# First weight block of layer 0 prepared in two halves, with its low part moved to the vector engine, and related schedule adjustments

A Trainium2 kernel in raw Bass, reviewed for correctness before it was run.

## The reference

~~~python
import jax, jax.numpy as jnp
from jax import lax
import numpy as np
D_MODEL = 1024
BATCH = 1
SEQ = 512
DEPTH = 2
N_MEM = 256
EPS = 1e-6
D_MIX = D_MODEL
MLA_HEADS = 8
MLA_NOPE = 64
MLA_ROPE = 32
MLA_V = 64
Q_LORA = 256
KV_LORA = 128
ROPE_THETA = 10000.0
Q_BLOCK = 128
MLA_WIDTH = MLA_HEADS * MLA_V
SG_HEADS = 8
SG_WIDTH = D_MIX - MLA_WIDTH
SG_HEAD_DIM = SG_WIDTH // SG_HEADS
CHUNK = 128
MEM_HEADS = 4
MEM_HEAD_DIM = D_MODEL // MEM_HEADS
D_FF = 2816
CONV_W = 3
IN_COLS = Q_LORA + KV_LORA + MLA_ROPE + 2 * SG_WIDTH
kernel_name = "hybrid_mla_gmlp_memory_convffn_encoder"
def rmsnorm(x, g):
    xf = x.astype(jnp.float32)
    y = xf * lax.rsqrt(jnp.mean(xf * xf, axis=-1, keepdims=True) + EPS)
    return (y * g.astype(jnp.float32)).astype(x.dtype)
def layernorm(x, g, b):
    xf = x.astype(jnp.float32)
    mu = jnp.mean(xf, axis=-1, keepdims=True)
    xc = xf - mu
    var = jnp.mean(xc * xc, axis=-1, keepdims=True)
    y = xc * lax.rsqrt(var + EPS) * g.astype(jnp.float32) + b.astype(jnp.float32)
    return y.astype(x.dtype)
def rope_tables(positions):
    half = MLA_ROPE // 2
    inv_freq = ROPE_THETA ** (-jnp.arange(half, dtype=jnp.float32) / half)
    ang = positions.astype(jnp.float32)[..., None] * inv_freq
    return jnp.cos(ang), jnp.sin(ang)
def apply_rope(x, cos, sin):
    x1, x2 = jnp.split(x, 2, axis=-1)
    c = cos.astype(x.dtype)
    s = sin.astype(x.dtype)
    return jnp.concatenate([x1 * c - x2 * s, x2 * c + x1 * s], axis=-1)
def mla_mixer(h_q, h_kv, k_pe, cos, sin, q_norm_g, w_uq, kv_norm_g, w_ukv):
    B, S, _ = h_q.shape
    q = (rmsnorm(h_q, q_norm_g) @ w_uq).reshape(B, S, MLA_HEADS, MLA_NOPE + MLA_ROPE)
    q_nope = q[..., :MLA_NOPE]
    q_pe = apply_rope(q[..., MLA_NOPE:], cos[:, :, None, :], sin[:, :, None, :])
    kv = (rmsnorm(h_kv, kv_norm_g) @ w_ukv).reshape(B, S, MLA_HEADS, MLA_NOPE + MLA_V)
    k_nope = kv[..., :MLA_NOPE]
    v = kv[..., MLA_NOPE:]
    k_pe = apply_rope(k_pe, cos, sin)
    scale = (MLA_NOPE + MLA_ROPE) ** -0.5
    nb = S // Q_BLOCK
    qn_blk = q_nope.reshape(B, nb, Q_BLOCK, MLA_HEADS, MLA_NOPE).transpose(1, 0, 2, 3, 4)
    qp_blk = q_pe.reshape(B, nb, Q_BLOCK, MLA_HEADS, MLA_ROPE).transpose(1, 0, 2, 3, 4)
    def attend(blk):
        qn, qp = blk
        s = (jnp.einsum('bqhd,bkhd->bhqk', qn, k_nope)
             + jnp.einsum('bqhr,bkr->bhqk', qp, k_pe))
        p = jax.nn.softmax(s.astype(jnp.float32) * scale, axis=-1).astype(v.dtype)
        return jnp.einsum('bhqk,bkhd->bqhd', p, v)
    o = lax.map(attend, (qn_blk, qp_blk))
    return o.transpose(1, 0, 2, 3, 4).reshape(B, S, MLA_WIDTH)
def spatial_gating_mixer(h_sg, ln_g, ln_b, w_s, b_s):
    B, S, _ = h_sg.shape
    z = jax.nn.gelu(h_sg)
    u, v = z[..., :SG_WIDTH], z[..., SG_WIDTH:]
    v = layernorm(v, ln_g, ln_b)
    nc = S // CHUNK
    v = v.reshape(B, nc, CHUNK, SG_HEADS, SG_HEAD_DIM)
    mixed = (jnp.einsum('hij,bcjhd->bcihd', w_s, v)
             + b_s.T[None, None, :, :, None])
    return u * mixed.reshape(B, S, SG_WIDTH)
def memory_attention(h, mem_h, w_mq, w_mkv, w_mo):
    B, S, _ = h.shape
    q = (h @ w_mq).reshape(B, S, MEM_HEADS, MEM_HEAD_DIM)
    kv = (mem_h @ w_mkv).reshape(B, -1, 2, MEM_HEADS, MEM_HEAD_DIM)
    k, v = kv[:, :, 0], kv[:, :, 1]
    s = jnp.einsum('bqhd,bmhd->bhqm', q, k).astype(jnp.float32) * (MEM_HEAD_DIM ** -0.5)
    p = jax.nn.softmax(s, axis=-1).astype(v.dtype)
    o = jnp.einsum('bhqm,bmhd->bqhd', p, v).reshape(B, S, D_MODEL)
    return o @ w_mo
def conv_ffn(h, w_up, conv_w, conv_b, w_down):
    S = h.shape[1]
    a = h @ w_up
    pad = CONV_W // 2
    ap = jnp.pad(a, ((0, 0), (pad, pad), (0, 0)))
    a = sum(ap[:, k:k + S] * conv_w[k] for k in range(CONV_W)) + conv_b
    g, up = jnp.split(a, 2, axis=-1)
    return (jax.nn.silu(g) * up) @ w_down
def setup_inputs(seed: int = 0) -> dict:
    key = jax.random.key(seed)
    ks = jax.random.split(key, 32)
    def nrm(k, shape, scale):
        return jax.random.normal(k, shape, jnp.float32) * scale
    def gain(k, shape):
        return 1.0 + 0.02 * jax.random.normal(k, shape, jnp.float32)
    L = DEPTH
    x = nrm(ks[0], (BATCH, SEQ, D_MODEL), 1.0)
    mem = nrm(ks[1], (BATCH, N_MEM, D_MODEL), 1.0)
    positions = (jnp.arange(SEQ, dtype=jnp.int32)[None, :]
                 + jax.random.randint(ks[2], (BATCH, 1), 0, 4096, dtype=jnp.int32))
    return {
        "x": x,
        "mem": mem,
        "positions": positions,
        "norm_mix_g": gain(ks[3], (L, D_MODEL)),
        "w_in": nrm(ks[4], (L, D_MODEL, IN_COLS), D_MODEL ** -0.5),
        "q_norm_g": gain(ks[5], (L, Q_LORA)),
        "w_uq": nrm(ks[6], (L, Q_LORA, MLA_HEADS * (MLA_NOPE + MLA_ROPE)), Q_LORA ** -0.5),
        "kv_norm_g": gain(ks[7], (L, KV_LORA)),
        "w_ukv": nrm(ks[8], (L, KV_LORA, MLA_HEADS * (MLA_NOPE + MLA_V)), KV_LORA ** -0.5),
        "sg_ln_g": gain(ks[9], (L, SG_WIDTH)),
        "sg_ln_b": nrm(ks[10], (L, SG_WIDTH), 0.02),
        "sg_w_s": nrm(ks[11], (L, SG_HEADS, CHUNK, CHUNK), 0.5 * CHUNK ** -0.5),
        "sg_b_s": gain(ks[12], (L, SG_HEADS, CHUNK)),
        "out_norm_mla_g": gain(ks[13], (L, MLA_WIDTH)),
        "out_norm_sg_g": gain(ks[14], (L, SG_WIDTH)),
        "w_out": nrm(ks[15], (L, D_MIX, D_MODEL), D_MIX ** -0.5),
        "norm_mem_g": gain(ks[16], (L, D_MODEL)),
        "mem_norm_g": gain(ks[17], (L, D_MODEL)),
        "w_mq": nrm(ks[18], (L, D_MODEL, D_MODEL), D_MODEL ** -0.5),
        "w_mkv": nrm(ks[19], (L, D_MODEL, 2 * D_MODEL), D_MODEL ** -0.5),
        "w_mo": nrm(ks[20], (L, D_MODEL, D_MODEL), D_MODEL ** -0.5),
        "norm_ffn_g": gain(ks[21], (L, D_MODEL)),
        "w_up": nrm(ks[22], (L, D_MODEL, 2 * D_FF), D_MODEL ** -0.5),
        "conv_w": nrm(ks[23], (L, CONV_W, 2 * D_FF), CONV_W ** -0.5),
        "conv_b": nrm(ks[24], (L, 2 * D_FF), 0.02),
        "w_down": nrm(ks[25], (L, D_FF, D_MODEL), D_FF ** -0.5),
        "final_norm_g": gain(ks[26], (D_MODEL,)),
    }
def reference(x, mem, positions, norm_mix_g, w_in, q_norm_g, w_uq, kv_norm_g, w_ukv,
              sg_ln_g, sg_ln_b, sg_w_s, sg_b_s, out_norm_mla_g, out_norm_sg_g, w_out,
              norm_mem_g, mem_norm_g, w_mq, w_mkv, w_mo, norm_ffn_g, w_up, conv_w,
              conv_b, w_down, final_norm_g):
    cos, sin = rope_tables(positions)
    c1 = Q_LORA
    c2 = c1 + KV_LORA
    c3 = c2 + MLA_ROPE
    for l in range(DEPTH):
        h = rmsnorm(x, norm_mix_g[l])
        proj = h @ w_in[l]
        h_q, h_kv, k_pe, h_sg = proj[..., :c1], proj[..., c1:c2], proj[..., c2:c3], proj[..., c3:]
        o_mla = mla_mixer(h_q, h_kv, k_pe, cos, sin, q_norm_g[l], w_uq[l], kv_norm_g[l], w_ukv[l])
        o_sg = spatial_gating_mixer(h_sg, sg_ln_g[l], sg_ln_b[l], sg_w_s[l], sg_b_s[l])
        o = jnp.concatenate([rmsnorm(o_mla, out_norm_mla_g[l]),
                             rmsnorm(o_sg, out_norm_sg_g[l])], axis=-1)
        x = x + o @ w_out[l]
        h = rmsnorm(x, norm_mem_g[l])
        m = rmsnorm(mem, mem_norm_g[l])
        x = x + memory_attention(h, m, w_mq[l], w_mkv[l], w_mo[l])
        h = rmsnorm(x, norm_ffn_g[l])
        x = x + conv_ffn(h, w_up[l], conv_w[l], conv_b[l], w_down[l])
    return rmsnorm(x, final_norm_g)
_drawn_inputs = setup_inputs
def setup_inputs(seed=0):
    import zlib
    import numpy as np
    out = dict(_drawn_inputs(seed))
    spreads = {}
    factors = {'q_norm_g': 5.062,
     'sg_ln_g': 8.0,
     'sg_ln_b': 8.0,
     'sg_b_s': 4.974,
     'out_norm_mla_g': 3.748,
     'out_norm_sg_g': 3.893,
     'norm_mem_g': 8.0,
     'mem_norm_g': 8.0,
     'norm_ffn_g': 3.752,
     'conv_b': 3.656,
     'final_norm_g': 2.814}
    for name, (base, spread) in spreads.items():
        noise = np.random.default_rng([zlib.crc32(name.encode()), seed]).standard_normal(out[name].shape)
        drawn = base * np.exp(spread * noise) if base else spread * noise
        out[name] = __import__('jax').numpy.asarray(drawn.astype(out[name].dtype))
    for name, factor in factors.items():
        out[name] = (out[name] * factor).astype(out[name].dtype)
    return out
~~~

## The kernel before

This version passed the check below.

Parts that the change does not touch are left out, as marked.

~~~python
import numpy as np
from contextlib import ExitStack
import concourse.bass as bass
from concourse import mybir
F32 = mybir.dt.float32
F32R = mybir.dt.float32r
I32 = mybir.dt.int32
ALU = mybir.AluOpType
ACT = mybir.ActivationFunctionType
AXX = mybir.AxisListType.X
P = 128
DEPTH, SEQ, D, N_MEM = 2, 512, 1024, 256
KD = D // P
TT = SEQ // P
EPS = 1e-6
HEADS, NOPE, ROPE, VD = 8, 64, 32, 64
QK = NOPE + ROPE
Q_LORA, KV_LORA = 256, 128
SG, SG_HEADS, SG_HD = 512, 8, 64
MEM_HEADS, MEM_HD = 4, 256
MT = N_MEM // P
D_FF = 2816
FT = D_FF // P
SCALE = float(QK) ** -0.5
MEM_SCALE = float(MEM_HD) ** -0.5
BLK = 1024
RAW, SPLIT = 4, 4
AHEAD = 3
B_LAT = 0
B_U = B_LAT + 4
B_WV = B_U + 4
B_V = B_WV + 2
B_HEAD = (B_WV + 1, B_V + 4, B_V + 5, B_V + 7)
B_WS = B_V + 6
B_OUT = B_V + 8
B_MK = B_OUT + 8
B_MV = B_MK + 8
B_MQ = B_MV + 8
B_MO = B_MQ + 8
B_UP = (B_MO + 8, B_MO + 8 + 24 + 12)
B_DN = (B_UP[0] + 24, B_UP[1] + 20)
GROUPS = (6, 5)
EARLY = 2
WARM = 16
BLOCKS = B_DN[1] + 10
assert BLOCKS % SPLIT == 0 and BLOCKS % RAW == 0
MIX, NQ, NKV, MLA, MTOK, MEM, FFN = range(7)
NORM_TILES = (8, 2, 1, 4, 8, 8, 8)
NORM_DIM = (D, Q_LORA, KV_LORA, HEADS * VD, D, D, D)
NORM_COLS = (SEQ, SEQ, SEQ, SEQ, N_MEM, SEQ, SEQ)
N_NORMS = len(NORM_TILES)
WIDE = {m: i for i, m in enumerate((MIX, NKV, NQ, MLA, MTOK, FFN))}
TOK = {m: i for i, m in enumerate((MIX, MEM))}
TILE0 = tuple(sum(NORM_TILES[:m]) for m in range(N_NORMS + 1))
ADD0 = tuple(sum(n - 1 for n in NORM_TILES[:m]) for m in range(N_NORMS + 1))
Y_TILES = tuple(0 if m in (MIX, NQ, MEM, FFN) else n for m, n in enumerate(NORM_TILES))
Y0 = tuple(sum(Y_TILES[:m]) for m in range(N_NORMS + 1))
G_MIX, G_Q, G_KV, G_MLA, G_SG, G_MTOK, G_MEM, G_FFN = 0, 8, 10, 11, 15, 19, 27, 35
C_BS = 43
C_W0, C_W1, C_W2, C_B = 51, 95, 139, 183
NPAR = 227
GAIN = (G_MIX, G_Q, G_KV, G_MLA, G_MTOK, G_MEM, G_FFN)
TWO_PI = 2 * np.pi
PI_A = 6.28125
PI_B = float(np.float32(np.round((TWO_PI - PI_A) * 2 ** 20) / 2 ** 20))
PI_C = float(np.float32(TWO_PI - PI_A - PI_B))
ROUND = 1.5 * 2.0 ** 23
PI_IN = 3.1415925
MIX_STEPS = ((3, 3), (4, 1), (4, 3), (5, 1))
GATED_STEPS = ((5, 2), (5, 3), (6, 0), (6, 1))
SCALED_STEPS = ((6, 2), (6, 3), (7, 0))
SQUARE_STEPS = ((4, 3), (5, 3), (7, 2))
ADD_STEPS = ((6, 1), (7, 3))
STAT_STEPS = ((0, 1), (0, 2), (0, 3), (1, 0))
NORM_STEPS = ((1, 1), (1, 3), (2, 1), (3, 1))
SPLIT_STEPS = ((1, 2), (2, 0), (2, 2), (3, 2))
class Signal:
    def __init__(self, ctx, nc, name, per_layer, start=0):
        self.sem = ctx.enter_context(nc.semaphore(name))
# ... lines 80 to 82 left out
def encoder_program(nc, blocks_d, xT_d, memT_d, pos_d, par_d, ln_d, fin_d, freq_d, out_d):
    with ExitStack() as ctx:
        def sb(name, shape, dt=F32):
            return ctx.enter_context(nc.sbuf_tensor(name, shape, dt))
# ... lines 87 to 131 left out
        acc_o, sq_o = work[:, 14, :], work[:, 15:17, :]
        conv = work[:, 0:8, :]
        lin = work[:, 14:18, :]
        bn = small[:, 0:24].rearrange("p (a b) -> p a b", a=4)
        mv = small[:, 24:32].rearrange("p (a b) -> p a b", a=4)
        sm_v, sm_r, sm_t = small[:, 32:36], small[:, 36:40], small[:, 40:44]
        mx, nmx, sums, rin = small[:, 44:48], small[:, 48:52], small[:, 52:56], small[:, 56:60]
        low_score = small[:, 64:68]
        rs_tok = small[:, 60:64]
        rsum = work[0:64, 11, :]
        hsum, hrec = small[:, 80:88], small[:, 88:96]
        ms, nms = small[:, 72:76], small[:, 76:80]
        ps = [ctx.enter_context(nc.psum_tensor(f"ps{i}", [P, SEQ], F32)) for i in range(8)]
        BM, BO = (0, 1, 2, 3), (4, 6, 7, 5)
        BA, BB = (0, 1, 2, 3), (4, 5, 6, 7)
        raw_in = [sig(f"raw_in{i}", 16 * BLOCKS // RAW) for i in range(RAW)]
        hi_done = sig("hi_done", BLOCKS)
        lo_done = sig("lo_done", BLOCKS)
        used = sig("used", BLOCKS, SPLIT)
        x_in = [ctx.enter_context(nc.semaphore(f"x_in{i}")) for i in range(KD // 2)]
        const_in = ctx.enter_context(nc.semaphore("const_in"))
        gain_in = [ctx.enter_context(nc.semaphore(f"gain_in{i}")) for i in range(2)]
        const_done = ctx.enter_context(nc.semaphore("const_done"))
        trig_dve = ctx.enter_context(nc.semaphore("trig_dve"))
        trig_act = ctx.enter_context(nc.semaphore("trig_act"))
        out_done = ctx.enter_context(nc.semaphore("out_done"))
        stored = ctx.enter_context(nc.semaphore("stored"))
        par_in = sig("par_in", 16)
        ln_in = sig("ln_in", 16)
        mem_in = sig("mem_in", 16)
        x_ready = sig("x_ready", 32, 8)
        down_mm = sig("down_mm", 3)
        sq_done = sig("sq_done", TILE0[-1])
        add_done = sig("add_done", ADD0[-1])
        ssq_done = sig("ssq_done", len(WIDE))
        nv_done = sig("nv_done", len(WIDE))
        ln_done = sig("ln_done", len(WIDE))
# ... lines 169 to 238 left out
        dve_passed = ctx.enter_context(nc.semaphore("dve_passed"))
        pe_passed = ctx.enter_context(nc.semaphore("pe_passed"))
        N_STEP = 77
# ... lines 242 to 248 left out
        def _(sp):
            sp.dma_start(mix_g[:, 0:KD], par_d[0, :, G_MIX:G_MIX + KD]).then_inc(gain_in[0], 16)
            for n in range(RAW):
                sp.dma_start(x[:, 2 * n:2 * n + 2, :], xT_d[:, 2 * n:2 * n + 2, :]).then_inc(x_in[n], 16)
                sp.dma_start(raw[:, n, :], blocks_d[n]).then_inc(raw_in[n].sem, 16)
            with sp.Fori(0, DEPTH * BLOCKS // RAW - 1) as i:
                for r in range(RAW):
                    sp.wait_ge(lo_done.sem, i * RAW + (r + 1))
                    sp.dma_start(raw[:, r, :],
                                 blocks_d[bass.ds(i * RAW + (r + RAW), 1), :, :].rearrange("a p n -> (a p) n"))\
                        .then_inc(raw_in[r].sem, 16)
            for t in range(KD):
                sp.wait_ge(out_done, t + 1)
                sp.dma_start(out_d[:, t, :], conv[:, t, :]).then_inc(stored, 16)
            sp.wait_ge(stored, 16 * KD)
        @block.gpsimd
        def _(gp):
# ... lines 266 to 276 left out
            def layer(l):
                def need(s, n):
                    gp.wait_ge(s.sem, s.at(l, n))
                def low(b, i=0, step=0):
                    gp.wait_ge(hi_done.sem, l * BLOCKS + i * step + (b + 1))
                    gp.tensor_tensor(w_lo[:, b % SPLIT, :], raw[:, b % RAW, :], w_hi[:, b % SPLIT, :].bitcast(F32),
                                     ALU.subtract).then_inc(lo_done.sem, 1)
                def lows(b0, n):
                    with gp.Fori(0, n // SPLIT) as i:
                        for r in range(SPLIT):
                            low(b0 + r, i, SPLIT)
                    for r in range(n // SPLIT * SPLIT, n):
                        low(b0 + r)
                def query_low(h):
                    need(qh_done, h + 1)
                    gp.tensor_tensor(q_lo[:, h % 2, :], qf[:, h % 2, :], q_hi[:, h % 2, :].bitcast(F32),
                                     ALU.subtract).then_inc(ql_done.sem, 1)
                def gate_low(t):
                    need(svh_done, t + 1)
                    gp.tensor_tensor(sv_lo[:, t, :], vt[:, t, :], sv_hi[:, t, :].bitcast(F32), ALU.subtract)\
                        .then_inc(svl_done.sem, 1)
                lows(0, B_V + AHEAD)
                for h in range(2):
                    query_low(h)
                for b in range(B_V + AHEAD, B_V + 7):
                    low(b)
                for h in range(HEADS):
                    if h % 2 == 1:
                        low(B_V + 7 + h // 2)
                    if h + 2 < HEADS:
                        query_low(h + 2)
                        if h in (2, 3):
                            gate_low(2 * h - 4)
                            gate_low(2 * h - 3)
                lows(B_OUT + 3, B_MO + AHEAD - (B_OUT + 3))
                def mprobs(i):
                    need(mrecip_done, i + 1)
                    gp.tensor_tensor(em[:, i % 4, :], em[:, i % 4, :],
                                     rin[:, i % 4:i % 4 + 1].to_broadcast([P, N_MEM]), ALU.mult)\
                        .then_inc(mprob_done.sem, 1)
# ... lines 317 to 322 left out
        def _(act):
# ... lines 324 to 326 left out
            for n in range(1, DEPTH):
                act.dma_start(mix_g[:, KD * n:KD * n + KD], par_d[n, :, G_MIX:G_MIX + KD]).then_inc(gain_in[1], 16)
            act.dma_start(mix_g[:, KD * DEPTH:KD * DEPTH + KD], fin_d).then_inc(gain_in[1], 16)
            def hi(l, m, t, x_tiles, later=0):
                act.wait_ge(x_ready.sem, x_ready.at(l, x_tiles))
                g = mix_g[:, bass.ds(l * KD + (later * KD + t), 1)] if m == MIX \
                    else par[:, GAIN[m] + t:GAIN[m] + t + 1]
                act.activation(h_hi[:, t, :], x[:, t, :], ACT.Copy, scale=g).then_inc(nhi_done.sem, 1)
            def square(l, m, t, later=0):
                if t == 1 and m > 0:
                    act.wait_ge(nlo_done.sem, nlo_done.at(l, TILE0[m]))
                if t >= 3:
                    act.wait_ge(add_done.sem, add_done.at(l, ADD0[m] + t - 2, later))
                act.activation(acc if t == 0 else sq[:, (t - 1) % 2, :], x[:, t, :], ACT.Square)\
                    .then_inc(sq_done.sem, 1)
            def hi_and_square(l, m, t, x_tiles, later=0):
                hi(l, m, t, x_tiles, later)
                square(l, m, t, later)
            act.wait_ge(gain_in[0], 16)
            def layer(l):
                def need(s, n):
                    act.wait_ge(s.sem, s.at(l, n))
                def split(b, i=0, step=0):
                    r = b % RAW
                    act.wait_ge(raw_in[r].sem,
                                l * (16 * BLOCKS // RAW) + i * (16 * step // RAW) + 16 * (b // RAW + 1))
                    act.wait_ge(used.sem,
                                l * BLOCKS + i * step + (b + 1))
                    act.activation(w_hi[:, b % SPLIT, :], raw[:, r, :], ACT.Copy).then_inc(hi_done.sem, 1)
                def ahead(b, i=0, step=0):
                    if b + AHEAD < BLOCKS:
                        split(b + AHEAD, i, step)
                def block_used(b):
                    need(used, b + 1)
                def squares(m, src, ready, acc_t=acc):
                    n = NORM_COLS[m]
                    for t in range(NORM_TILES[m]):
                        ready(t)
                        if t == 1 and m > 0:
                            need(nlo_done, TILE0[m])
                        if t >= 3:
                            need(add_done, ADD0[m] + t - 2)
                        dst = acc_t if t == 0 else sq[:, (t - 1) % 2, :]
                        act.activation(dst[:, 0:n], src(t), ACT.Square).then_inc(sq_done.sem, 1)
                def root(m, v=nv, r=r0):
                    n = NORM_COLS[m]
                    need(nv_done, WIDE[m] + 1)
                    act.activation(r[:, 0:n], v[:, 0:n], ACT.Ln).then_inc(ln_done.sem, 1)
                    need(ln_done, WIDE[m] + 1)
                    act.activation(r[:, 0:n], r[:, 0:n], ACT.Exp, scale=-0.5).then_inc(r0_done.sem, 1)
                def his(m, dst, blocks={}):
                    n = NORM_COLS[m]
                    for t in range(NORM_TILES[m]):
                        if t in blocks:
                            ahead(blocks[t])
                        need(y_done, Y0[m] + t + 1)
                        act.activation(dst(t), sq[:, t % 2, 0:n], ACT.Copy,
                                       scale=par[:, GAIN[m] + t:GAIN[m] + t + 1]).then_inc(nhi_done.sem, 1)
                def small_root(i):
                    need(s_v, i + 1)
                    act.activation(sm_r, sm_v, ACT.Ln).then_inc(s_ln.sem, 1)
                    need(s_ln, i + 1)
                    act.activation(sm_r, sm_r, ACT.Exp, scale=-0.5).then_inc(s_r0.sem, 1)
                act.dma_start(par[:, :], par_d[bass.ds(l, 1), :, :].rearrange("a p n -> (a p) n"))\
                    .then_inc(par_in.sem, 16)
                if l == 0:
                    for t in range(KD):
                        hi(0, MIX, t, t + 1 - 8)
                        if t % 2 == 0 and t < 2 * RAW:
                            split(t // 2)
                        if t == 1:
                            square(0, MIX, 0)
                        if t >= 1:
                            square(0, MIX, t)
                    act.wait_ge(gain_in[1], 16 * DEPTH)
                else:
                    for b in range(AHEAD):
                        split(b)
                    for t in range(EARLY, KD):
                        hi_and_square(l, MIX, t, t + 1 - 8)
                for b in range(B_LAT + (l == 0), B_LAT + 4):
                    ahead(b)
                    if l == 0 and b == B_LAT + 2:
                        act.wait_ge(trig_dve, 1)
                        act.activation(turn_q[64:128, 0, :], work[64:128, 0, :], ACT.Sin).then_inc(trig_act, 1)
                act.preload_act_table_set("natural_log_exp_and_others")
                root(MIX)
                small_root(0)
                need(par_in, 16)
                block_used(B_LAT + 3)
                for j in range(2):
                    act.activation(cq_hi[:, j, :], ps[4 + j][:, :], ACT.Copy, scale=par[:, G_Q + j:G_Q + j + 1])\
                        .then_inc(nhi_done.sem, 1)
                    act.activation((acc, sq[:, 0, :])[j], ps[4 + j][:, :], ACT.Square).then_inc(sq_done.sem, 1)
                squares(NKV, lambda t: lat_kv, lambda t: need(lat_done, 1), acc_t=sq[:, 1, :])
                ahead(B_U)
                need(kpe_ready, 1)
                for p in range(2):
                    act.activation(k_hi[64:128, p, :], ps[7][64:128, :], ACT.Copy).then_inc(kpe_hi.sem, 1)
                ahead(B_U + 1)
                root(NKV, nv_kv)
# ... lines 428 to 435 left out
                for t in range(TT):
                    if t < TT - 1:
                        need(wv_mm, t + 1)
                    else:
                        block_used(B_WV)
                    act.activation(v_hi[:, t, :], ps[BB[t]][:, :], ACT.Copy).then_inc(vh_done.sem, 1)
                for t in range(TT):
                    act.activation(u[:, t, :], ps[BA[t]][:, :], ACT.Gelu_apprx_tanh, scale=rs_tok[:, t:t + 1])\
                        .then_inc(u_done.sem, 1)
                ahead(B_HEAD[0])
                def q_part(h):
                    need(qf_done, h + 1)
                    act.activation(q_hi[:, h % 2, :], qf[:, h % 2, :], ACT.Copy).then_inc(qh_done.sem, 1)
                def k_part(h):
                    if h % 2 == 0:
                        need(kp_mm, h // 2 + 1)
                    else:
                        block_used(B_HEAD[h // 2])
                    act.activation(k_hi[0:64, h % 2, :], ps[k_bank(h)][0:64, :], ACT.Copy).then_inc(kh_done.sem, 1)
                def exps(i):
                    need(nmax_done, i + 1)
# ... lines 457 to 468 left out
                def copy_sums(h):
                    need(spread, h + 1)
                    if h > 0:
                        need(o_done, h)
                    act.activation(rsum, ps[3][0:64, :], ACT.Copy).then_inc(rsum_done.sem, 1)
                def square_output(t):
                    need(o_done, 2 * t + 2)
# ... lines 476 to 502 left out
                for i in range(HEADS * TT):
# ... lines 504 to 527 left out
                    if (h, t) in SPLIT_STEPS:
                        g = SPLIT_STEPS.index((h, t))
                        need(vn_done, g + 1)
                        act.activation(sv_hi[:, g, :], vt[:, g, :], ACT.Copy).then_inc(svh_done.sem, 1)
                gate_turned(2)
                copy_sums(HEADS - 1)
# ... lines 534 to 624 left out
                def up_group(half, r, i, step):
# ... lines 626 to 643 left out
                    for j in range(2):
                        act.wait_ge(prod_done.sem, l * FT + i * (2 * step) + (2 * g + j + 1))
                        dst = hid_hi[:, bass.ds(i * (2 * step) + (2 * r + j), 1), :] if step \
                            else hid_hi[:, 2 * r + j:2 * r + j + 1, :]
                        act.activation(dst, conv[:, bank + 2 * j:bank + 2 * j + 1, :], ACT.Copy).then_inc(fh_done.sem, 1)
                for half in range(2):
                    peeled = 0
# ... lines 651 to 676 left out
        def _(dve):
# ... lines 678 to 706 left out
            def low_and_add(l, m, t, later=0):
                dve.wait_ge(nhi_done.sem, nhi_done.at(l, TILE0[m] + t + 1, later))
                g = mix_g[:, bass.ds(l * KD + (later * KD + t), 1)] if m == MIX \
                    else par[:, GAIN[m] + t:GAIN[m] + t + 1]
                dve.scalar_tensor_tensor(out=h_lo[:, t, :], in0=x[:, t, :], scalar=g, in1=h_hi[:, t, :].bitcast(F32),
                                         op0=ALU.mult, op1=ALU.subtract).then_inc(nlo_done.sem, 1)
                if t >= 1:
                    dve.wait_ge(sq_done.sem, sq_done.at(l, TILE0[m] + t + 1, later))
                    if t >= 2:
                        dve.wait_ge(add_done.sem, add_done.at(l, ADD0[m] + t - 1, later))
                    dve.tensor_tensor(acc, acc, sq[:, (t - 1) % 2, :], ALU.add).then_inc(add_done.sem, 1)
            def adds(l, m, first=1, end=None):
                n = NORM_COLS[m]
                for t in range(first, end or NORM_TILES[m]):
                    dve.wait_ge(sq_done.sem, sq_done.at(l, TILE0[m] + t + 1))
                    if t >= 2:
                        dve.wait_ge(add_done.sem, add_done.at(l, ADD0[m] + t - 1))
                    dve.tensor_tensor(acc[:, 0:n], acc[:, 0:n], sq[:, (t - 1) % 2, 0:n], ALU.add)\
                        .then_inc(add_done.sem, 1)
            def layer_tools(l):
                count = [0]
# ... lines 728 to 745 left out
                def apply(m, src, hi, lo):
# ... lines 747 to 752 left out
                    for t in range(NORM_TILES[m]):
                        if t + 1 < NORM_TILES[m]:
                            y(t + 1)
                        need(nhi_done, TILE0[m] + t + 1)
                        dve.scalar_tensor_tensor(out=lo(t), in0=sq[:, t % 2, 0:n],
                                                 scalar=par[:, GAIN[m] + t:GAIN[m] + t + 1], in1=hi(t).bitcast(F32),
                                                 op0=ALU.mult, op1=ALU.subtract).then_inc(nlo_done.sem, 1)
                def small_root(i, out=sm_t):
                    need(s_r0, i + 1)
                    link(dve.tensor_tensor(sm_t, sm_r, sm_r, ALU.mult))
                    link(dve.scalar_tensor_tensor(out=sm_t, in0=sm_t, scalar=-0.5, in1=sm_v, op0=ALU.mult, op1=ALU.mult))
                    link(dve.scalar_tensor_tensor(out=out, in0=sm_t, scalar=1.5, in1=sm_r, op0=ALU.add, op1=ALU.mult))
                return need, link, mean_square, newton, apply, small_root, count
            def layer(l):
                need, link, mean_square, newton, apply, small_root, count = layer_tools(l)
                def token_sums(m):
                    need(ssq_tok, TOK[m] + 1)
                if l == 0:
                    first_tiles(0)
                    for t in range(KD):
                        low_and_add(l, MIX, t)
                        if t < KD // 2 - 1:
                            first_tiles(t + 1)
                    angles()
                    dve.wait_ge(gain_in[1], 16 * DEPTH)
                else:
                    for t in range(EARLY, KD):
                        low_and_add(l, MIX, t)
                mean_square(MIX, 0)
                token_sums(MIX)
                dve.tensor_scalar(sm_v, ps[1][:, 0:TT], 1.0 / D, EPS, ALU.mult, ALU.add).then_inc(s_v.sem, 1)
                newton(MIX)
                small_root(0, rs_tok)
                need(used, B_LAT + 4)
                dve.tensor_tensor(lat_kv, ps[6][:, :], rs, ALU.mult).then_inc(lat_done.sem, 1)
                dve.tensor_tensor(key, ps[7][64:128, :], rs[64:128, :], ALU.mult).then_inc(lat_done.sem, 1)
                for j in range(2):
                    need(nhi_done, TILE0[NQ] + j + 1)
                    need(sq_done, TILE0[NQ] + j + 1)
                    dve.scalar_tensor_tensor(out=cq_lo[:, j, :], in0=ps[4 + j][:, :], scalar=par[:, G_Q + j:G_Q + j + 1],
                                             in1=cq_hi[:, j, :].bitcast(F32), op0=ALU.mult, op1=ALU.subtract)\
                        .then_inc(nlo_done.sem, 1)
                adds(l, NQ)
                need(lat_done, 2)
# ... lines 797 to 827 left out
                def k_part(h):
                    need(kh_done, h + 1)
                    dve.tensor_tensor(k_lo[0:64, h % 2, :], ps[k_bank(h)][0:64, :], k_hi[0:64, h % 2, :].bitcast(F32),
                                      ALU.subtract).then_inc(kl_done.sem, 1)
                def maximum(i, mm, done, scores, minus_scale):
                    c = slice(i % 4, i % 4 + 1)
# ... lines 834 to 854 left out
                def add_square(t):
                    need(sq_done, TILE0[MLA] + t + 1)
                    if t >= 2:
                        need(add_done, ADD0[MLA] + t - 1)
                    dve.tensor_tensor(acc_o, acc_o, sq_o[:, (t - 1) % 2, :], ALU.add).then_inc(add_done.sem, 1)
                def turned_lo(i):
                    need(pth_done, i + 1)
                    h, t = divmod(i, TT)
                    c = slice(P * t, P * t + P)
                    dve.tensor_tensor(pt_lo[h % 2][:, :, c], ps[i % 2][:, :].rearrange("p (k q) -> p k q", k=TT),
                                      pt_hi[h % 2][:, :, c].bitcast(F32), ALU.subtract).then_inc(ptl_done.sem, 1)
                def statistics(src, t):
                    link(dve.bn_stats(bn[:, t, :], src[:, t, :]))
# ... lines 868 to 880 left out
                def gate_turned(f):
                    need(sgh_done, f + 1)
                    dve.scalar_tensor_tensor(out=h_lo[:, 4 + f, :], in0=ps[2][:, :],
                                             scalar=par[:, G_SG + f:G_SG + f + 1], in1=h_hi[:, 4 + f, :].bitcast(F32),
                                             op0=ALU.mult, op1=ALU.subtract).then_inc(sgl_done.sem, 1)
                for h in range(2):
                    q_part(h)
# ... lines 888 to 962 left out
                def values_lo(g):
                    for j in range(MT):
                        need(vmh_done, MT * g + j + 1)
                        dve.tensor_tensor(vm_lo[:, 2 * j + g, :], ps[4 + 2 * g + j][:, :],
                                          vm_hi[:, 2 * j + g, :].bitcast(F32), ALU.subtract).then_inc(vml_done.sem, 1)
                for g in range(2):
                    for t in range(4 * g, 4 * g + 4):
                        low_and_add(l, MEM, t)
                    for j in range(4):
                        need(kmh_done, 4 * g + j + 1)
                        dve.tensor_tensor(km_lo[:, 4 * g + j, :], ps[(BB, BA)[g][j]][:, 0:N_MEM],
                                          km_hi[:, 4 * g + j, :].bitcast(F32), ALU.subtract).then_inc(kml_done.sem, 1)
                values_lo(0)
                token_sums(MEM)
# ... lines 977 to 981 left out
                def queries_lo(g):
                    for j in range(4):
                        need(qmh_done, 4 * g + j + 1)
                        dve.tensor_tensor(qm_lo[:, 4 * g + j, :], ps[(BA, BB)[g][j]][:, :],
                                          qm_hi[:, 4 * g + j, :].bitcast(F32), ALU.subtract).then_inc(qml_done.sem, 1)
                queries_lo(0)
                def mmax(i):
                    maximum(i, mscore_mm, mnmax_done, ps[BM[i % 4]][:, 0:N_MEM], nms)
                def mturned_lo(i):
# ... lines 991 to 993 left out
                    dve.tensor_tensor(pm_lo[h % 2][:, :, c], ps[4 + i % 2][:, 0:MT * P].rearrange("p (k q) -> p k q", k=MT),
                                      pm_hi[h % 2][:, :, c].bitcast(F32), ALU.subtract).then_inc(pml_done.sem, 1)
                def outputs(h):
                    for j in range(2):
                        need(omh_done, 2 * h + j + 1)
                        dve.tensor_tensor(qm_lo[:, 2 * h + j, :], ps[6 + j][:, :],
                                          qm_hi[:, 2 * h + j, :].bitcast(F32), ALU.subtract).then_inc(oml_done.sem, 1)
                for i in range(4):
                    mmax(i)
# ... lines 1003 to 1021 left out
                def up_group(half, r, i, step):
# ... lines 1023 to 1039 left out
                    def product(j):
# ... lines 1041 to 1044 left out
                        dve.tensor_tensor(c, c, conv[:, bank + 2 * j + 1, :], ALU.mult).then_inc(prod_done.sem, 1)
                    def low(j):
                        dve.wait_ge(fh_done.sem, l * FT + i * (2 * step) + (2 * g + j + 1))
                        at = bass.ds(i * (2 * step) + (2 * r + j), 1) if step else slice(2 * r + j, 2 * r + j + 1)
                        dve.tensor_tensor(hid_lo[:, at, :], conv[:, bank + 2 * j:bank + 2 * j + 1, :],
                                          hid_hi[:, at, :].bitcast(F32), ALU.subtract).then_inc(fl_done.sem, 1)
                    dve.wait_ge(used.sem, l * BLOCKS + i * (4 * step) + (B_UP[half] + 4 * r + 4 + SPLIT))
                    if g:
                        dve.wait_ge(taps.sem, l * (4 * FT) + i * (8 * step) + 8 * g)
# ... lines 1054 to 1084 left out
            for j in range(4):
# ... lines 1086 to 1088 left out
                else:
                    dve.wait_ge(used.sem, used.at(DEPTH - 1, BLOCKS))
                dve.tensor_tensor(x[:, t, :], x[:, t, :], ps[BA[j]][:, :], ALU.add).then_inc(x_ready.sem, 1)
                if j > 0:
                    adds(DEPTH, MIX, t - 1, t)
            adds(DEPTH, MIX, 7, 8)
            mean_square(MIX, 4)
            newton(MIX)
            for t in range(KD):
                dve.scalar_tensor_tensor(out=conv[:, t, :], in0=x[:, t, :], scalar=mix_g[:, DEPTH * KD + t:DEPTH * KD + t + 1],
                                         in1=rs, op0=ALU.mult, op1=ALU.mult).then_inc(out_done, 1)
        @block.tensor
        def _(pe):
            pe.wait_ge(const_done, 3)
            for _ in range(WARM):
                pe.matmul(ps[0][:, 0:P], ones[:, :], ones[:, :], start=True, stop=True)
            def layer(l):
                def need(s, n):
                    pe.wait_ge(s.sem, s.at(l, n))
                def block_ready(b, i=0, step=0):
                    pe.wait_ge(lo_done.sem, l * BLOCKS + i * step + (b + 1))
                def product3(out, a_hi, a_lo, b_hi, b_lo, first, last):
                    pe.matmul(out, a_hi, b_hi, start=first, stop=False)
                    pe.matmul(out, a_hi, b_lo, start=False, stop=False)
                    return pe.matmul(out, a_lo, b_hi, start=False, stop=last)
                def sum_squares(m, bank, acc_t=acc):
                    n = NORM_COLS[m]
                    if NORM_TILES[m] > 1:
                        need(add_done, ADD0[m + 1])
                    else:
                        need(sq_done, TILE0[m] + 1)
                    pe.matmul(ps[bank][:, 0:n], ones[:, :], acc_t[:, 0:n], start=True, stop=True)\
                        .then_inc(ssq_done.sem, 1)
                def token_sums(m, bank):
                    need(add_done, ADD0[m + 1])
                    for t in range(TT):
                        last = pe.matmul(ps[bank][:, t:t + 1], acc[:, P * t:P * t + P], ones[:, 0:1], start=True, stop=True)
                    last.then_inc(ssq_tok.sem, 1)
                def halves(b, width):
# ... lines 1128 to 1130 left out
                def turns(n, final):
                    return [(jk, j) for j in range(n) for jk in range(2)] if final \
                        else [(jk, j) for jk in range(2) for j in range(n)]
                def project(b0, banks, x_hi, x_lo, ready, n=SEQ, cols=None, blocks=4, i=0, step=0,
                            between=None, norm_after=None, order=None, tile_mm=None,
                            bank_free=lambda j: None):
                    order = order or list(range(blocks))
                    for n_kp, kp in enumerate(order):
# ... lines 1139 to 1143 left out
                        for jk, j in turns(len(banks), final):
# ... lines 1145 to 1153 left out
                            if tile_mm and final and jk == 1 and j < len(banks) - 1:
                                last.then_inc(tile_mm.sem, 1)
                        last.then_inc(used.sem, 1)
                def project_tokens(b0, banks, x_hi, x_lo, ready, between=None, at=2, tile_mm=None):
                    for kp in range(4):
                        if between and kp == at:
# ... lines 1160 to 1162 left out
                        for jk, j in turns(len(banks), kp == 3):
# ... lines 1164 to 1167 left out
                            last = product3(ps[banks[j]][:, :], x_hi[:, k, c], x_lo[:, k, c],
                                            wh[:, jk, :], wl[:, jk, :], k == 0, k == 7)
                            if tile_mm and k == 7 and j < len(banks) - 1:
                                last.then_inc(tile_mm.sem, 1)
                        last.then_inc(used.sem, 1)
                def normed(m):
                    return lambda k: need(nlo_done, TILE0[m] + k + 1)
                def latent_sums():
                    need(lat_done, 2)
                    need(nlo_done, TILE0[NQ] + 2)
                    sum_squares(NKV, 5, acc_t=sq[:, 1, :])
                    sum_squares(NQ, 4)
                    need(key_turned, 1)
                    pe.matmul(ps[7][:, :], pairs[64:128, :], key, start=True, stop=True).then_inc(kpe_ready.sem, 1)
                def mixers_norm():
                    need(x_ready, 0)
                    sum_squares(MIX, 0)
                    token_sums(MIX, 1)
                project(B_LAT, BB, h_hi, h_lo, normed(MIX),
                        cols=[slice(0, 128), slice(128, 256), slice(256, 384), slice(320, 448)],
                        between=mixers_norm)
                need(s_v, 1)
                project_tokens(B_U, BA, h_hi, h_lo, lambda k: None, between=latent_sums, at=1)
                block_ready(B_WV)
                wh, wl = halves(B_WV, 512)
                need(nlo_done, TILE0[NKV] + 1)
                for t in range(TT):
                    c = slice(P * t, P * t + P)
                    last = product3(ps[BB[t]][:, :], ckv_hi[:, 0, c], ckv_lo[:, 0, c], wh[:, 0, :], wl[:, 0, :],
                                    True, True)
                    if t < TT - 1:
                        last.then_inc(wv_mm.sem, 1)
                last.then_inc(used.sem, 1)
                def q_proj(h):
                    b = B_HEAD[h // 2]
                    if h % 2 == 0:
                        block_ready(b)
                    wh, wl = halves(b, BLK)
                    if h >= 2:
                        need(kl_done, h)
                    else:
# ... lines 1209 to 1214 left out
                def k_proj(h):
# ... lines 1216 to 1222 left out
                    product3(ps[k_bank(h)][0:NOPE, :], wh[:, 0, c], wl[:, 0, c], ckv_hi[:, 0, :], ckv_lo[:, 0, :],
                             True, True).then_inc((used if h % 2 else kp_mm).sem, 1)
                def scores(i):
                    h, t = divmod(i, TT)
# ... lines 1227 to 1262 left out
                def mix(n):
# ... lines 1264 to 1269 left out
                    for s in range(2 * n, 2 * n + 2):
                        c = slice(SG_HD * s, SG_HD * s + SG_HD)
                        out = ps[2][:, (s % 2) * 256:(s % 2) * 256 + 256].rearrange("p (c d) -> p c d", c=TT)
                        last = product3(out, wh[:, s, :], wl[:, s, :], sv_hi[:, :, c], sv_lo[:, :, c], True, True)
                    last.then_inc((mix_mm if n < SG_HEADS // 2 - 1 else used).sem, 1)
                def turn_gated(f):
                    if f == 0:
# ... lines 1277 to 1373 left out
                def output_part(k):
# ... lines 1375 to 1385 left out
                    if k % 2 == 1:
                        last.then_inc(used.sem, 1)
                for i in range(MEM_HEADS * TT):
                    h, t = divmod(i, TT)
# ... lines 1390 to 1481 left out
def kernel(**inputs):
# ... lines 1483 to 1496 left out
    freq[64:, 0] = np.tile(inv, 4)
# ... lines 1498 to 1511 left out
    args = [nc.dram_tensor(f"{n}_d", v.shape, mybir.dt.from_np(v.dtype), kind="ExternalInput").ap()
            for n, v in arrays.items()]
    out = nc.dram_tensor("outT_d", (P, KD, SEQ), F32, kind="ExternalOutput").ap()
# ... lines 1515 to 1519 left out
~~~

## The change

The change shortens the start of layer 0. The first weight block is split into its high and low parts in two 512-column halves, so the tensor engine can begin the k=0 products before the second half is ready. The low halves are computed on the vector engine instead of GpSimd, which then starts at block 1. In layer 0 the scalar engine also holds block 4 until the norm's adds are finished, and the latent square sums move one weight block later in the tensor engine's stream.

~~~diff
--- before.py
+++ after.py
@@ -146,8 +146,10 @@
         BA, BB = (0, 1, 2, 3), (4, 5, 6, 7)
         raw_in = [sig(f"raw_in{i}", 16 * BLOCKS // RAW) for i in range(RAW)]
         hi_done = sig("hi_done", BLOCKS)
         lo_done = sig("lo_done", BLOCKS)
+        half_hi = ctx.enter_context(nc.semaphore("half_hi"))
+        half_lo = ctx.enter_context(nc.semaphore("half_lo"))
         used = sig("used", BLOCKS, SPLIT)
         x_in = [ctx.enter_context(nc.semaphore(f"x_in{i}")) for i in range(KD // 2)]
         const_in = ctx.enter_context(nc.semaphore("const_in"))
         gain_in = [ctx.enter_context(nc.semaphore(f"gain_in{i}")) for i in range(2)]
@@ -294,9 +296,14 @@
                 def gate_low(t):
                     need(svh_done, t + 1)
                     gp.tensor_tensor(sv_lo[:, t, :], vt[:, t, :], sv_hi[:, t, :].bitcast(F32), ALU.subtract)\
                         .then_inc(svl_done.sem, 1)
-                lows(0, B_V + AHEAD)
+                if l == 0:
+                    for b in range(1, SPLIT):
+                        low(b)
+                    lows(SPLIT, B_V + AHEAD - SPLIT)
+                else:
+                    lows(0, B_V + AHEAD)
                 for h in range(2):
                     query_low(h)
                 for b in range(B_V + AHEAD, B_V + 7):
                     low(b)
@@ -352,8 +359,13 @@
                                 l * (16 * BLOCKS // RAW) + i * (16 * step // RAW) + 16 * (b // RAW + 1))
                     act.wait_ge(used.sem,
                                 l * BLOCKS + i * step + (b + 1))
                     act.activation(w_hi[:, b % SPLIT, :], raw[:, r, :], ACT.Copy).then_inc(hi_done.sem, 1)
+                def split_first():
+                    act.wait_ge(raw_in[0].sem, 16)
+                    act.wait_ge(used.sem, 1)
+                    act.activation(w_hi[:, 0, 0:512], raw[:, 0, 0:512], ACT.Copy).then_inc(half_hi, 1)
+                    act.activation(w_hi[:, 0, 512:BLK], raw[:, 0, 512:BLK], ACT.Copy).then_inc(hi_done.sem, 1)
                 def ahead(b, i=0, step=0):
                     if b + AHEAD < BLOCKS:
                         split(b + AHEAD, i, step)
                 def block_used(b):
@@ -391,9 +403,11 @@
                     .then_inc(par_in.sem, 16)
                 if l == 0:
                     for t in range(KD):
                         hi(0, MIX, t, t + 1 - 8)
-                        if t % 2 == 0 and t < 2 * RAW:
+                        if t == 0:
+                            split_first()
+                        elif t % 2 == 0 and t < 2 * RAW:
                             split(t // 2)
                         if t == 1:
                             square(0, MIX, 0)
                         if t >= 1:
@@ -404,8 +418,10 @@
                         split(b)
                     for t in range(EARLY, KD):
                         hi_and_square(l, MIX, t, t + 1 - 8)
                 for b in range(B_LAT + (l == 0), B_LAT + 4):
+                    if l == 0 and b == B_LAT + 1:
+                        need(add_done, ADD0[MIX] + KD - 1)
                     ahead(b)
                     if l == 0 and b == B_LAT + 2:
                         act.wait_ge(trig_dve, 1)
                         act.activation(turn_q[64:128, 0, :], work[64:128, 0, :], ACT.Sin).then_inc(trig_act, 1)
@@ -770,8 +786,15 @@
                 if l == 0:
                     first_tiles(0)
                     for t in range(KD):
                         low_and_add(l, MIX, t)
+                        if t == 0:
+                            dve.wait_ge(half_hi, 1)
+                            dve.tensor_tensor(w_lo[:, 0, 0:512], raw[:, 0, 0:512], w_hi[:, 0, 0:512].bitcast(F32),
+                                              ALU.subtract).then_inc(half_lo, 1)
+                            dve.wait_ge(hi_done.sem, 1)
+                            dve.tensor_tensor(w_lo[:, 0, 512:BLK], raw[:, 0, 512:BLK], w_hi[:, 0, 512:BLK].bitcast(F32),
+                                              ALU.subtract).then_inc(lo_done.sem, 1)
                         if t < KD // 2 - 1:
                             first_tiles(t + 1)
                     angles()
                     dve.wait_ge(gain_in[1], 16 * DEPTH)
@@ -1105,9 +1128,12 @@
             def layer(l):
                 def need(s, n):
                     pe.wait_ge(s.sem, s.at(l, n))
                 def block_ready(b, i=0, step=0):
-                    pe.wait_ge(lo_done.sem, l * BLOCKS + i * step + (b + 1))
+                    if l == 0 and b == 0:
+                        pe.wait_ge(half_lo, 1)
+                    else:
+                        pe.wait_ge(lo_done.sem, l * BLOCKS + i * step + (b + 1))
                 def product3(out, a_hi, a_lo, b_hi, b_lo, first, last):
                     pe.matmul(out, a_hi, b_hi, start=first, stop=False)
                     pe.matmul(out, a_hi, b_lo, start=False, stop=False)
                     return pe.matmul(out, a_lo, b_hi, start=False, stop=last)
@@ -1182,13 +1208,17 @@
                 def mixers_norm():
                     need(x_ready, 0)
                     sum_squares(MIX, 0)
                     token_sums(MIX, 1)
-                project(B_LAT, BB, h_hi, h_lo, normed(MIX),
+                def first_inputs(k):
+                    if l == 0 and k == 1:
+                        pe.wait_ge(lo_done.sem, 1)
+                    need(nlo_done, TILE0[MIX] + k + 1)
+                project(B_LAT, BB, h_hi, h_lo, first_inputs,
                         cols=[slice(0, 128), slice(128, 256), slice(256, 384), slice(320, 448)],
                         between=mixers_norm)
                 need(s_v, 1)
-                project_tokens(B_U, BA, h_hi, h_lo, lambda k: None, between=latent_sums, at=1)
+                project_tokens(B_U, BA, h_hi, h_lo, lambda k: None, between=latent_sums, at=2 if l == 0 else 1)
                 block_ready(B_WV)
                 wh, wl = halves(B_WV, 512)
                 need(nlo_done, TILE0[NKV] + 1)
                 for t in range(TT):
~~~

## The check

The check is the build for the chip, then a run in the instruction-level simulator with its race detector on. The run must end, and the outputs must be finite and agree with the reference within bounds. The ways it can end:

A. it passes
B. a data race: two accesses to the same memory (SBUF, PSUM or DRAM) that nothing orders, a PSUM bank conflict among them
C. a semaphore race: a wait that different increments can meet, or an increment or clear that is not ordered with a wait and can change what the wait sees
D. deadlock or hang: instructions wait on each other for ever, whether the build finds the cycle, the simulator stops, or the run times out
E. NaN or inf turns up in an output or on the way
F. wrong values: finite, but they differ from the reference by more than the check allows
G. a read of memory that was never written or still holds another tile's data, or an access out of bounds
H. the build refuses the kernel: no space, an operand or instruction that the hardware rules do not allow, or a check of the builder such as low-precision accumulation
I. the chip stops the program with an error

## The review, before the run

**Counts.** In layer 0 `hi_done` gets one increment for block 0, from the second activation of `split_first`. `split(1)` then brings it to 2, which is what GpSimd's `low(1)` waits for. `lo_done` gets one increment from DVE and 123 from GpSimd, 124 = `BLOCKS` in all, so layer 1's offsets still hold. `B_V + AHEAD` is 13. The new `low(1..3)` plus `lows(4, 9)` cover 1–3, two trips of four (4–11), then 12. No block is skipped or done twice. `half_hi` and `half_lo` each have one increment and one wait.

**w_hi / w_lo slot 0.**
- ACT writes columns 0:512, then `half_hi`, DVE, `half_lo`, and PE's `block_ready(0)`.
- The k=0 products read only the first half.
- Before k=1, `first_inputs` waits `lo_done >= 1`. DVE raised that after its own `hi_done >= 1` wait, so both second halves are covered.
- This relies on `project` calling `ready(k)` before each k. The old `normed(MIX)` needed the same.
- `split(4)` overwrites the slot after `used >= 5`, and now also after `add_done >= 7`, which follows DVE's reads. GpSimd's `low(4)` follows through `hi_done >= 5`.

**raw slot 0.** SP refills it on `lo_done >= 1`. DVE's last read carries that increment, and ACT's reads come before it through `hi_done`.

**Two engines on one semaphore.** This place deserves the least trust. `lo_done >= 1`, waited on by SP and PE, must mean DVE's increment and not GpSimd's for block 1.
- GpSimd's increment needs `hi_done >= 2`, from `split(1)` at t=2.
- `split(1)` follows `hi(2)`, which waits `x_ready >= 3`.
- `x_ready` tiles 2 and 3 should come from `first_tiles(1)`. DVE issues that after the new subtracts, because the insertion stands before `if t < KD // 2 - 1: first_tiles(t + 1)`.
- With in-order completion on DVE, block 0's increment therefore precedes block 1's, and the wait has one meaning.
- The body of `first_tiles` is not shown. If it raises `x_ready` with a sequencer-only increment, that increment does not prove the subtract finished, and the chain weakens to a semaphore race. The Trainium skill's page "PSUM — Partial Sum Buffer" warns of this difference between engine and sequencer instructions.

**Static layer index.** GpSimd and PE now test `l == 0`. ACT and DVE already did. If GpSimd's `layer` ran under a register-valued loop from 0, the test could not select the first trip. The call is not shown. A Python loop fits the style, and the risk is small.

**Deadlock.**
- DVE waits for `split_first`, which needs only `hi(0)`, the first DMA and the initial `used` credit.
- `hi(2)` waits for `first_tiles(1)`, behind DVE's subtracts, whose inputs ACT has already issued.
- `need(add_done, ADD0[MIX] + KD - 1)` is 7. DVE makes seven adds from squares ACT issued earlier, and none needs block 4. No cycle.
- With `at=2`, PE uses blocks 4 and 5 before `latent_sums`. ACT splits blocks 4–7 before its `kpe_ready` wait, so they are available.

**PSUM.** `latent_sums` writes banks 4, 5 and 7, while `project_tokens` writes 0–3. Moving it past block 5 removes no ordering before `B_WV` reuses banks 4–7. `block_ready(B_WV)` still needs block 8, which ACT splits after reading bank 7.

**Legality and numerics.** The DVE subtract has the form GpSimd used. Both inputs start at partition 0, and DVE already subtracts into other low tiles the same way. The halves 0:512 and 512:1024 cover `BLK`, the values are unchanged, and two more semaphores should fit.

The add wait looks like port management. By the Trainium skill's page "SBUF — State Buffer", a vector operation with two SBUF inputs and a GpSimd read contend for a port, so holding block 4 keeps GpSimd's `low(4)` off DVE's critical adds.

Chances: A 69%, B 8%, C 13%, D 3%, E 1%, F 2%, G 1%, H 2%, I 1%.

Forecast: A

## The result

The version failed with a semaphore race.

~~~text
SemaphoreRace: Pool (I-141) increments semaphore 105:lo_done from 1 to 2 and is not ordered after SP (I-13314)'s wait for it >= 1, which can be met by DVE (I-3313) (incremented it to 1) and also by this update: on hardware the wait may pass after either.
~~~

## The repair

A later version passed the same check. Against the failing version:

~~~diff
--- before.py
+++ after.py
@@ -292,18 +292,19 @@
                 def query_low(h):
                     need(qh_done, h + 1)
                     gp.tensor_tensor(q_lo[:, h % 2, :], qf[:, h % 2, :], q_hi[:, h % 2, :].bitcast(F32),
                                      ALU.subtract).then_inc(ql_done.sem, 1)
                 def gate_low(t):
                     need(svh_done, t + 1)
                     gp.tensor_tensor(sv_lo[:, t, :], vt[:, t, :], sv_hi[:, t, :].bitcast(F32), ALU.subtract)\
                         .then_inc(svl_done.sem, 1)
                 if l == 0:
+                    gp.wait_ge(lo_done.sem, 1)
                     for b in range(1, SPLIT):
                         low(b)
                     lows(SPLIT, B_V + AHEAD - SPLIT)
                 else:
                     lows(0, B_V + AHEAD)
                 for h in range(2):
                     query_low(h)
                 for b in range(B_V + AHEAD, B_V + 7):
                     low(b)
~~~

## Why

The change gave `lo_done` a second incrementing engine. Before it, every increment in the printed lines came from GpSimd, in `low(b)`. The count n could then only mean that the low parts of the first n blocks were finished.

Now DVE finishes block 0 in layer 0: its second subtract ends with `ALU.subtract).then_inc(lo_done.sem, 1)`. GpSimd starts at block 1 with `for b in range(1, SPLIT):` and `low(b)`. The waits still take the count as a block number.

The message follows from these lines:
- The SP wait for >= 1 is `sp.wait_ge(lo_done.sem, i * RAW + (r + 1))` at i = 0, r = 0, the only trip where that sum is 1. It guards the refill of `raw` slot 0.
- The DVE increment from 0 to 1 is the one for block 0.
- The Pool increment from 1 to 2 is GpSimd's first, `low(1)` in layer 0.

`low(1)` waits only on `hi_done`, for 2. ACT brings `hi_done` to 2 in `split(1)`. That split waits on `raw_in[1]`, on `used >= 2`, and through the preceding `hi` on `x_ready`. Given the `SPLIT` starting credit, `used >= 2` needs no block consumed. None of these waits is on `lo_done` or `half_lo`, the semaphores that signal DVE's subtracts.

The checker therefore reported that the Pool increment, too, can meet SP's wait. If GpSimd's lands first, `lo_done` reaches 1 with block 1 done and block 0 not. SP's wait passes and its DMA may overwrite `raw[:, 0, :]` while DVE is still reading it. The tensor engine's new `pe.wait_ge(lo_done.sem, 1)` in `first_inputs` has the same double meaning.

The one candidate chain runs through `x_ready`: the subtracts, then `first_tiles(1)` on DVE, then `hi(2)`, `split(1)` and `low(1)`. Its first link would be program order on DVE between the subtract and whatever raises `x_ready`, and no printed line in between waits for a semaphore on the subtract. The tool's message shows that this chain either does not exist or is not accepted as order. The body of `first_tiles` is left out, so which of the two holds is not settled.

The repair is the single line `gp.wait_ge(lo_done.sem, 1)` before `low(1)`. GpSimd has made no increment at that point, so only DVE's can satisfy the wait. Every GpSimd increment then comes after DVE's. The value 1 means block 0, and the value n means blocks 0 to n − 1 again.

The repair orders the Pool increment after DVE's increment, not after SP's wait. The check passed with that, so this ordering is enough for the check. It cures the fault rather than hiding it, because the count has one meaning again for SP, PE and GpSimd alike.

It adds no cycle: in the printed lines DVE's increment depends on ACT's `split_first` and on nothing that GpSimd does after this wait, and the repaired run ended. Layer 1 needs no such line, because GpSimd makes all its increments there. The repair has no unrelated lines.

In the original change, the `need(add_done, ...)` before block 4, the `at=2` shift and the `half_hi`/`half_lo` pair are not the cause. Giving the DVE increment for block 0 its own semaphore would be another route, not run. What the added wait costs in time is not shown.

## On a chip

Possibly: if GpSimd's increment landed first, SP could refill `raw` slot 0 under DVE's subtract, giving wrong numbers with nothing in the printed code to catch it. The tensor engine is held further: before k = 1 it also waits for `nlo_done` to count tile 1, which DVE raises with an instruction that stands after both subtracts in its stream. How likely that order is depends on `first_tiles`, which is left out, and on timing that was not run. This rests on the code and the tool's message.

## The review in hindsight

The review found the right spot. It named "Two engines on one semaphore" as the place deserving least trust, identified both waiters, and said the chain might weaken "to a semaphore race". It still gave C 13% and forecast A.

The step that went wrong is "With in-order completion on DVE, block 0's increment therefore precedes block 1's, and the wait has one meaning." It let program order on one engine stand in for a semaphore, on top of an `x_ready` increment that was only expected to come from `first_tiles(1)`.

The printed lines argue against that. `low` on GpSimd waits on `hi_done` alone, and no wait on DVE's subtract lies on the way to it. In `low_and_add`, DVE waits on `add_done`, a semaphore it increments itself, so for `acc` at least this kernel does not lean on DVE program order. With no explicit edge from DVE's increment to GpSimd's, the suspicion was open and should have weighed more in the forecast. The left-out body of `first_tiles` is no fault of the review.

The block counts, the deadlock argument and the PSUM argument were consistent with the run of the repaired version.

## What to carry to other kernels

When work moves from one engine to another and both increment the same counting semaphore, look for an explicit wait that orders the second engine's first increment after the first engine's increments. Without it, a wait for n may no longer say which n items are done, even when the total count is right. Do not close that gap with program order on one engine and a chain through unrelated semaphores where a link of the chain is a sequencer-only increment with neither a wait on the work before it nor an explicit drain: that increment does not prove the work finished. Here one wait by the second engine on the shared semaphore, before its first increment, was enough for the check.
